# A change to a kernel

A Trainium2 kernel in raw Bass. Each change is traced through the code before it is run; then its result is given, and at the end why.

## The inputs

From the reference program:

~~~python
D_MODEL = 1024
BATCH = 1
SEQ = 256
DEPTH = 1
D_MIX = D_MODEL
N_MIXERS = 4
GROUP_W = D_MIX // N_MIXERS
CONF_KERNEL = 31
CONF_GROUPS = 4
GN_EPS = 1e-5
SCONV_KERNEL = 3
ATT_HEADS = 4
HEAD_DIM = GROUP_W // ATT_HEADS
MOBA_BLOCK = 256
MOBA_TOP_K = 3
Q_BLOCK = 128
LRU_BLOCKS = 4
LRU_BLOCK_W = GROUP_W // LRU_BLOCKS
LRU_CONV = 4
LRU_C = 8.0
D_FF = 4 * D_MODEL
RMS_EPS = 1e-6
CONF_COLS = 2 * GROUP_W
SC_COLS = 3 * GROUP_W
ATT_COLS = 3 * GROUP_W
LRU_COLS = 2 * GROUP_W
IN_COLS = CONF_COLS + SC_COLS + ATT_COLS + LRU_COLS
DEPTH_2 = 2
N_META = 16
N_A_LAYERS = DEPTH_2 // 2
N_B_LAYERS = DEPTH_2 - N_A_LAYERS
POOL_WINDOWS = (2, 4, 8, 16)
POOL_GROUP = D_MODEL // len(POOL_WINDOWS)
SB_HEADS = 16
SB_HEAD_DIM = D_MODEL // SB_HEADS
PEER_HEADS = 8
PEER_N_KEYS = 128
PEER_N_EXPERTS = PEER_N_KEYS * PEER_N_KEYS
PEER_TOPK = 16
PEER_QUERY_DIM = 256
PEER_HALF = PEER_QUERY_DIM // 2
PEER_CHUNK = 16
EPS = 1e-6
_drawn_inputs = setup_inputs
def setup_inputs(seed=0):
    out = dict(first_inputs(seed))
    for name, value in second_inputs(seed + 1).items():
        if name != "x":
            out[name + "_2"] = value
    return out
def setup_inputs(seed=0):
    import zlib
    import numpy as np
    out = dict(_drawn_inputs(seed))
    spreads = {}
    factors = {'conf_dw_b': 2.699,
     'conf_gn_b': 4.446,
     'lru_ba': 8.0,
     'lru_bx': 8.0,
     'norm_mix_2': 6.02,
     'norm_ffn_2': 3.685,
     'kv_norm_2': 6.039,
     'k_norm_2': 8.0,
     'q_norm_2': 8.0}
    for name, (base, spread) in spreads.items():
        noise = np.random.default_rng([zlib.crc32(name.encode()), seed]).standard_normal(out[name].shape)
        drawn = base * np.exp(spread * noise) if base else spread * noise
        out[name] = __import__('jax').numpy.asarray(drawn.astype(out[name].dtype))
    for name, factor in factors.items():
        out[name] = (out[name] * factor).astype(out[name].dtype)
    return out
~~~

## The kernel

This version passes the check below. Parts that the changes do not touch are left out, as marked.

~~~python
import math
from contextlib import ExitStack
import concourse.bass as bass
from concourse import mybir
F32, BF16 = mybir.dt.float32, mybir.dt.bfloat16
I32, U32 = mybir.dt.int32, mybir.dt.uint32
ALU = mybir.AluOpType
ACT = mybir.ActivationFunctionType
X = mybir.AxisListType.X
P = 128
BANK = 512
D = 1024
KD = D // P
T = 256
NT = T // P
META = 16
L = META + T
GW = 256
NC = GW // P
DFF = 4096
CHUNK = 512
FT = CHUNK // P
CONF_K, SC_K, LRU_K = 31, 3, 4
ATT_H, HD = 4, 64
LRU_C = 8.0
EPS, GN_EPS = 1e-6, 1e-5
PH, KEYS, TOPK = 8, 128, 16
EXPERTS = KEYS * KEYS
RING = 8
RING_W = 6
DEEP = 4
NEG = -1.0e30
MASKED = -3.0e38
POOL_GROUPS = 4
V_CONF = 0
V_SC = V_CONF + CONF_K * NC
V_LRUW = V_SC + SC_K * NC
V_DWB = V_LRUW + LRU_K * NC
V_GNG, V_GNB, V_LRUB, V_BA, V_BX, V_LAM = (V_DWB + NC * i for i in range(1, 7))
V_CHAN = V_LAM + NC
G_PREMIX, G_PREMLP, G_MIX0, G_KV, G_MIX1 = (V_CHAN + KD * i for i in range(5))
V_GAIN = 5 * KD
V_K = V_CHAN + V_GAIN
V_Q = V_K + 1
VECS = V_Q + 1
def program(nc, x, pre_mix_g, w_in, conf_dw_w, conf_dw_b, conf_gn_g, conf_gn_b, sconv_w, lru_conv_w,
            lru_conv_b, lru_wa, lru_ba, lru_wx, lru_bx, lru_lam, w_out, post_mix_g, pre_mlp_g, mlp_w1,
            mlp_w2, post_mlp_g, meta_tokens, norm_mix, norm_ffn, pool_w, pool_scale, kv_norm, w_kv,
            k_norm, w_q, q_norm, w_o, peer_wq, peer_keys, peer_uv, out):
    ctx = ExitStack()
    with ctx:
        def sb(name, shape, dt=F32):
            return ctx.enter_context(nc.sbuf_tensor(name, shape, dt))
        named, count = {}, {}
        def S(name):
            if name not in named:
                named[name] = nc.alloc_semaphore(name=name)
                count[name] = 0
            return named[name]
        def forget(kept):
            gone = [name for name in named if name not in kept]
            nc.clear_and_free_semaphores([named.pop(name) for name in gone])
            for name in gone:
                del count[name]
            nc.all_engine_barrier()
        def step(engine, instruction, signals):
            instruction.then_inc(S(signals), 1)
            count[signals] += 1
            engine.wait_ge(S(signals), count[signals])
        W = 16912
        big = sb("big", [P, W + 16384])
        h = sb("residual", [P, 3, D])
        hn = sb("normed", [P, NT, D])
        ua = sb("ua", [P, 18 * 256])
        sc = sb("sc", [P, 17 * 256])
        gb = sb("gain_rows", [P, 2, D])
        vec = sb("vectors", [P, VECS])
        ident = sb("ident", [P, P])
        group_mean = sb("group_mean", [P, P])
        zeros = sb("zeros", [P, P], BF16)
        eps_col = sb("eps", [P, 1])
        half_col = sb("half", [P, 1])
        stats = sb("stats", [P, 12])
        lam_s = sb("softplus_lam", [P, 6 * NC])
        lam8 = sb("minus_8_softplus", [P, NC])
        att_m = sb("att_m", [P, 2 * ATT_H])
        att_s = sb("att_s", [P, 2 * ATT_H])
        placed = sb("placed", [P, RING, 32])
        sel32 = sb("sel32", [P, 32])
        sel16 = sb("sel16", [P, META])
        head_sums = sb("head_sums", [P, 24])
        ratio = sb("ratio", [P, POOL_GROUPS, META])
        ratio_i = sb("ratio_i", [P, META], I32)
        work = sb("work", [P, 3, 256])
        ints = sb("ints", [P, 2, TOPK], I32)
        half_v = sb("half_v", [P, 2, TOPK])
        half_i = sb("half_i", [P, 2, TOPK], U32)
        half_f = sb("half_f", [P, 2, TOPK])
        best = sb("best", [P, DEEP, TOPK])
        best_at = sb("best_at", [P, TOPK], U32)
        pos_f = sb("pos_f", [P, 2, TOPK])
        picked = sb("picked", [P, 2, TOPK])
        expert = sb("expert", [P, DEEP, TOPK], U32)
        neg_best = sb("neg_best", [P, DEEP])
        gate = sb("gate", [P, DEEP, TOPK])
        gate_sum = sb("gate_sum", [P, DEEP])
        dots = sb("dots", [P, 2, TOPK])
        weight = sb("weight", [P, TOPK])
        iota16 = sb("iota16", [P, TOPK])
        iota16_i = sb("iota16_i", [P, TOPK], I32)
        ps = ctx.enter_context(nc.psum_tensor("ps", [P, 8 * BANK], F32))
        def bank(b, n=1):
            return ps[:, BANK * b:BANK * (b + n)]
        def cut(ap, lo, a, b):
            return ap[:, lo:lo + a * b].rearrange("p (a b) -> p a b", a=a)
        win = [cut(big, 4096 * c, KD, CHUNK) for c in range(5)]
        wout = cut(big, 5 * 4096, KD, D)
        tail = 28672
        alibi = cut(big, tail, ATT_H, 384)
        soft = cut(big, tail + 1536, ATT_H, 384)
        bd = big[:, tail + 3072:tail + 3584].rearrange("p (w c n) -> p w c n", w=2, c=NC)
        alibi_i = big[:, tail + 3584:tail + 3968].bitcast(I32)
        probs_t = cut(big, 0, ATT_H, 384)
        r_s, i_s, a_s, th_s, b_s = (cut(big, 1536 + 512 * i, NC, T) for i in range(5))
        sg, ub, uc, uq, uk, uv, gg, xc, gd = (cut(ua, 512 * i, NC, T) for i in range(9))
        zpad = cut(sc, 0, NC, CONF_K - 1 + T)
        spad = cut(sc, 572, NC, SC_K - 1 + T)
        xpad = cut(sc, 1088, NC, LRU_K - 1 + T)
        conv = cut(sc, 1606, NC, T)
        ht = cut(sc, 2118, KD, T)
        yt = hn[:, :, :].rearrange("p t (a n) -> p (t a) n", n=T)
        tmp = sc[:, 0:2048].rearrange("p (t n) -> p t n", t=NT)
        lam = [lam_s[:, NC * i:NC * (i + 1)] for i in range(6)]
        vrows = gb[:, 1, 0:P]
        grows = gb[:, 1, P:2 * P]
        w1b = [cut(big, 4096, KD, CHUNK), cut(big, 8192, KD, CHUNK)]
        w2b = [cut(big, 12288, FT, D), cut(big, 0, FT, D)]
        h2t = cut(ua, 0, KD, T)
        relu = cut(sc, 0, 2, T)
        act2 = cut(sc, 512, 4, T)
        KV0 = META + P
        keys_t0 = gb[:, :, :].rearrange("p a (j n) -> p (a j) n", n=KEYS)
        hnt = cut(big, 6144, KD, L)
        pooled = cut(big, 7168, KD, L)
        poolw = cut(big, 4096, 2 * POOL_GROUPS, GW)
        scale_row, ffn0_row = big[:, 12288:13312], big[:, 0:1024]
        ffn0_rows = big[:, 9344:10368]
        query_rows = [big[:, 2048:3072], big[:, 3072:4096]]
        band, before = cut(ua, 2048, POOL_GROUPS, P), cut(ua, 2560, POOL_GROUPS, META)
        meta_before, meta_band = (cut(ua[0:META], 2624 + 64 * i, POOL_GROUPS, META) for i in range(2))
        hnm = ua[0:META, 2752:2752 + D]
        meta_t, meta_pooled = (cut(ua, 3776 + P * i, KD, META) for i in range(2))
        spread = ua[0:META, 4032:4032 + P]
        meta_poolw = hn[:, :, :].rearrange("p t (a n) -> p (t a) n", n=GW)
        meta_keys = hn[:, :, :].rearrange("p t (j n) -> p (t j) n", n=KEYS)
        meta_scale, meta_gain = gb[0:META, 0, :], sc[0:META, 1536:1536 + D]
        meta_rows = sc[0:META, 2560:2560 + D]
        meta_bank, meta_banks = bank(6), bank(6, 2)
        UP_BANKS = 2
        meta_q = sc[:, 3584:3584 + BANK]
        HEAD = P + META
        q_meta = cut(big, W + 2048, 2, PH * HEAD)
        meta_x, meta_sum = big[:, W + 4608:W + 4608 + D], big[:, W + 5632:W + 5632 + D]
        meta_ring = [big[:, W + 8192 + D * i:W + 8192 + D * (i + 1)] for i in range(RING)]
        qt = cut(ua, 0, 2 * PH, L)
        scores = cut(sc, 0, 2 * PH + 1, 256)
        wq_peer = cut(big, W, KD, 2 * D)
        unseen, seen = big[:, 16512:16512 + L], big[:, 16784:16784 + P]
        ring_w = [big[:, W + D * i:W + D * (i + 1)] for i in range(RING_W)]
        kv_in = [cut(big, W + 6144, KD, META + P), cut(big, W + 6144, KD, P)]
        att_y = cut(big, W + 6144, KD, P)
        raw, sq, rows_n = (big[:, W + 7296 + D * i:W + 7296 + D * (i + 1)] for i in range(3))
        raw_m, kn_m = (big[0:HD, W + 10368 + BANK * i:W + 10368 + BANK * (i + 1)] for i in range(2))
        rows_m = big[0:META, W + 10368:W + 11392]
        Z = (META + P, L)
        tanh = [cut(big, W + 10368, 4, z) for z in Z]
        keep = [cut(big, W + 11456, 4, z + 1) for z in Z]
        wt = cut(big, W + 12548, 2, 4 * P)
        q_in = cut(big, W + 12548, KD, P)
        wt_meta = cut(big, W + 13572, 2, 2 * P)
        qt1 = cut(big, W + 10368, 2 * PH, P)
        k_t, q_t = cut(ua, 0, KD, L), cut(ua, KD * L, KD, P)
        v_meta = gb[0:META, 1, :]
        keys_t1 = cut(sc, 0, 2 * PH, KEYS)
        ring_at = [8320, 10368, 12416, 14464, 2048, 4096, 0]
        early_slot, late_slot = hn[:, :, :].rearrange("p t d -> p (t d)"), big[:, W + 14336:W + 16384]
        X_TILES = [(P, t, META + P * t) for t in range(NT)]
        META_TILE = (META, NT, 0)
        def normed(t):
            return (ffn0_rows, hn[:, 1, :])[t]
        def tile_banks(t):
            return bank(2 * t, 2)
        def act_squares(act, rows, t, tag, scratch):
            step(act, nc.scalar.activation(scratch[0:rows], h[0:rows, t, :], ACT.Square,
                                           accum_out=stats[0:rows, t:t + 1]), "act_order")
            act_root_mean(act, rows, t, tag)
        def act_root_mean(act, rows, t, tag):
            step(act, nc.scalar.activation(stats[0:rows, 6 + t:7 + t], stats[0:rows, t:t + 1], ACT.Sqrt, scale=1.0 / D,
                                           bias=eps_col[0:rows]), tag + "_std")
        def dve_inverse_rms(dve, n, rows, t, tag):
            dve.wait_ge(S(tag + "_std"), n + 1)
            step(dve, nc.vector.reciprocal(stats[0:rows, 9 + t:10 + t], stats[0:rows, 6 + t:7 + t]), "dve_order")
        def ffn0_transposes(pe, t):
            pe.wait_ge(S("ffn0_normed"), t + 1)
            for k in range(KD):
                last = nc.tensor.transpose(bank(4 * t + k // 4)[:, P * (k % 4):P * (k % 4 + 1)],
                                           normed(t)[:, P * k:P * (k + 1)], ident[:])
            last.then_inc(S("ffn0_t"), 1)
        def ffn0_transposes_out(dve, t):
            at = first_column(t)
            dve.wait_ge(S("ffn0_t"), t + 1)
            for j in range(2):
                nc.vector.tensor_copy(hnt[:, 4 * j:4 * j + 4, at:at + P], cut(bank(4 * t + j), 0, 4, P))\
                    .then_inc(S("ffn0_t_out"), 1)
        QUADS = 4
        TOK = P // QUADS
        def tile_units(layer, t):
            return [(layer, t, g, half) for g in range(QUADS) for half in range(2)]
        UNITS = tile_units(0, 0) + tile_units(0, 1) + tile_units(1, 0) + tile_units(1, 1)
        L0_UNITS = 16
        META_UNIT = len(UNITS)
        SPLIT, SLOTS = TOPK * L0_UNITS, TOPK * len(UNITS)
        SLOT_MOVES = 7 * TOPK
        def first_column(t):
            return META + P * t
        def opens_group(u):
            return u == 0 or UNITS[u][:3] != UNITS[u - 1][:3]
        def closes_group(u):
            return u + 1 == len(UNITS) or opens_group(u + 1)
        def group_of(u):
            return sum(opens_group(i) for i in range(u + 1)) - 1
        def slots_done(engine, name, n):
            layer = 0 if n <= SPLIT else 1
            engine.wait_ge(S(f"{name}{layer}"), n - SPLIT * layer)
        def pair_row(n):
            if n % RING == RING - 1:
                return early_slot if n < SLOT_MOVES else late_slot
            at = ring_at[n % RING]
            return big[:, at:at + 2 * D]
        def loaded(n):
            return S(f"pair{n % RING}_loaded{n // SPLIT}")
        def loads_of(n):
            return 16 * (n % SPLIT // RING + 1)
        rows_x = bank(2, 2)
        def ffn0_norm(dve, t):
            dve_inverse_rms(dve, t, P, t, "ffn0")
            step(dve, nc.vector.scalar_tensor_tensor(normed(t), h[:, t, :], stats[:, 9 + t:10 + t], ffn0_row,
                                                     ALU.mult, ALU.mult), "ffn0_normed")
        SCORE_ORDER = [0, 1, 2, 3, 4, 5, 6, 7, 8, 10, 12, 14, 9, 11, 13, 15]
        def query_rows_pe(pe, half):
            if half:
                pe.wait_ge(S("ffn0_scores_out"), 1)
            for b in range(2):
                at = D * half + BANK * b
                for k in range(KD):
                    last = nc.tensor.matmul(bank(6 + b), hnt[:, k, META:META + P], wq_peer[:, k, at:at + BANK],
                                            start=(k == 0), stop=(k == KD - 1))
                last.then_inc(S("q_rows_done"), 1)
        def query_rows_act(act, half):
            for b in range(2):
                act.wait_ge(S("q_rows_done"), 2 * half + b + 1)
                nc.scalar.activation(query_rows[half][:, BANK * b:BANK * (b + 1)], bank(6 + b), ACT.Copy)\
                    .then_inc(S("q_rows"), 1)
        def query_columns_pe(pe, half):
            if half:
                pe.wait_ge(S("q0_out"), 2)
            for b in range(2):
                pe.wait_ge(S("q_rows"), 2 * half + b + 1)
                for c in range(4):
                    hp = 4 * b + c
                    last = nc.tensor.transpose(bank(4 + b)[:, P * c:P * (c + 1)],
                                               query_rows[half][:, P * hp:P * (hp + 1)], ident[:])
                last.then_inc(S("q0_t"), 1)
        def query_columns_to(half, b):
            return qt[:, PH * half + 4 * b:PH * half + 4 * b + 4, META:META + P], cut(bank(4 + b), 0, 4, P)
        def query_columns_act(act, half, b):
            act.wait_ge(S("q0_t"), 2 * half + b + 1)
            to, psum = query_columns_to(half, b)
            nc.scalar.activation(to, psum, ACT.Copy).then_inc(S("q0_out"), 1)
        def query_columns_dve(dve, half, b):
            dve.wait_ge(S("q0_t"), 2 * half + b + 1)
            to, psum = query_columns_to(half, b)
            nc.vector.tensor_copy(to, psum).then_inc(S("q0_out"), 1)
        def late_query_pe(pe, hp):
            at = first_column(1)
            if hp >= 2:
                pe.wait_ge(S("ffn0_q_out"), hp - 1)
            for k in range(KD):
                last = nc.tensor.matmul(bank(4 + hp % 2)[:, 0:P], wq_peer[:, k, P * hp:P * (hp + 1)],
                                        hnt[:, k, at:at + P], start=(k == 0), stop=(k == KD - 1))
            last.then_inc(S("ffn0_q_done"), 1)
        def late_query_act(act, hp):
            at = first_column(1)
            act.wait_ge(S("ffn0_q_done"), hp + 1)
            nc.scalar.activation(qt[:, hp, at:at + P], bank(4 + hp % 2)[:, 0:P], ACT.Copy).then_inc(S("ffn0_q_out"), 1)
        def scores0_pe(pe, n, q_ready=0):
            m = nc.tensor
            _, t, g, half = UNITS[SCORE_ORDER[n]]
            to = bank(6 + n % 2)
            if n < PH:
                pe.wait_ge(S("q0_out"), 2 * half + 2)
            else:
                pe.wait_ge(S("ffn0_q_out"), q_ready)
            if n >= 2:
                pe.wait_ge(S("ffn0_scores_out"), n - 1)
            for p in range(2):
                at = first_column(t) + TOK * g
                for j in range(QUADS):
                    hp = 2 * (QUADS * half + j) + p
                    last = m.matmul(to[TOK * j:TOK * (j + 1), P * p:P * (p + 1)], qt[:, hp, at:at + TOK],
                                    keys_t0[:, hp, :], start=True, stop=True)
            last.then_inc(S("ffn0_scores_done"), 1)
        def scores0_act(act, n):
            act.wait_ge(S("ffn0_scores_done"), n + 1)
            nc.scalar.activation(scores[:, SCORE_ORDER[n], :], bank(6 + n % 2)[:, 0:256], ACT.Copy)\
                .then_inc(S("ffn0_scores_out"), 1)
        def peer_head_pe(pe):
            ffn0_transposes(pe, 0)
            pe.wait_ge(S("ffn0_t_out"), 2)
            pe.wait_ge(S("peer_wq0_loaded"), 32)
            query_rows_pe(pe, 0)
            query_columns_pe(pe, 0)
            pe.wait_ge(S("keys0_loaded"), 16)
            scores0_pe(pe, 0)
            query_rows_pe(pe, 1)
            query_columns_pe(pe, 1)
            scores0_pe(pe, 1)
            pe.wait_ge(S("h1"), 2)
            unit_rows(pe, 0)
            for n in range(2, PH):
                scores0_pe(pe, n)
            ffn0_transposes(pe, 1)
        def peer_head_act(act):
            act.wait_ge(S("h1"), 1)
            act_squares(act, P, 0, "ffn0", ua[:, 0:D])
            query_rows_act(act, 0)
            query_columns_act(act, 0, 0)
            scores0_act(act, 0)
            act.wait_ge(S("h1"), 2)
            act_squares(act, P, 1, "ffn0", sc[:, 1024:2048])
            query_rows_act(act, 1)
            for b in range(2):
                query_columns_act(act, 1, b)
            for n in range(1, PH):
                scores0_act(act, n)
        LATE_QUERIES = 4
        def late_queries_pe(pe, x):
            hp = x - LATE_QUERIES
            if hp == 0:
                pe.wait_ge(S("ffn0_t_out"), 4)
            if 0 <= hp < 2 * PH:
                late_query_pe(pe, hp)
                if hp in (9, 11, 13, 15):
                    scores0_pe(pe, PH + (hp - 9) // 2, PH)
            if 2 * PH <= hp < 2 * PH + QUADS:
                scores0_pe(pe, PH + QUADS + hp - 2 * PH, 2 * PH)
        def late_queries_act(act, x):
            hp = x - LATE_QUERIES
            if 0 <= hp < 2 * PH:
                late_query_act(act, hp)
                if hp in (9, 11, 13, 15):
                    scores0_act(act, PH + (hp - 9) // 2)
            if 2 * PH <= hp < 2 * PH + QUADS:
                scores0_act(act, PH + QUADS + hp - 2 * PH)
        META_SCORES = 16
        def score_slot(u):
            return u if u < L0_UNITS else META_SCORES if u == META_UNIT else PH + u % PH
        def scores_ready(dve, u):
            if u == META_UNIT:
                return
            if u < L0_UNITS:
                dve.wait_ge(S("ffn0_scores_out"), SCORE_ORDER.index(u) + 1)
            else:
                _, t, _, half = UNITS[u]
                dve.wait_ge(S("f_scores_out"), 2 * t + half + 1)
        def route(dve, u, stage):
            v = nc.vector
            meta = u == META_UNIT
            at, layer = (0, 0) if meta else (u % DEEP, UNITS[u][0])
            row = 2.0 if meta else 1.0
            w0, w1, w2 = (work[:, i, :] for i in range(3))
            square = [P, TOPK, TOPK]
            def done(instruction):
                dve.drain()
            def top16(values, index, source, rest):
                done(v.max(values[:, 0:8], source))
                done(v.max_index(index[:, 0:8], values[:, 0:8], source))
                done(v.match_replace(rest, values[:, 0:8], source, MASKED))
                done(v.max(values[:, 8:16], rest))
                done(v.max_index(index[:, 8:16], values[:, 8:16], rest))
            if stage < 2:
                if stage == 0:
                    scores_ready(dve, u)
                part = slice(P * stage, P * (stage + 1))
                top16(half_v[:, stage, :], half_i[:, stage, :], scores[:, score_slot(u), part], w1[:, part])
            if stage == 2:
                v.tensor_scalar(half_f[:, 0, :], half_i[:, 0, :], row * KEYS, float(layer * EXPERTS),
                                ALU.mult, ALU.add)
                v.tensor_scalar(half_f[:, 1, :], half_i[:, 1, :], row, None, ALU.mult)
                sums = w2.rearrange("p (i j) -> p i j", i=TOPK)
                done(v.tensor_tensor(sums, half_v[:, 0, :].unsqueeze(2).broadcast_to(square),
                                     half_v[:, 1, :].unsqueeze(1).broadcast_to(square), ALU.add))
                top16(best[:, at, :], best_at[:], w2, w0)
            if stage == 3:
                v.tensor_scalar(neg_best[:, at:at + 1], best[:, at, 0:1], -1.0, None, ALU.mult)\
                    .then_inc(S("meta_best_ready" if meta else "best_ready"), 1)
                v.tensor_scalar(ints[:, 0, :], best_at[:].bitcast(I32), 4, None, ALU.logical_shift_right)
                done(v.tensor_scalar(ints[:, 1, :], best_at[:].bitcast(I32), TOPK - 1, None, ALU.bitwise_and))
                done(v.tensor_copy(pos_f[:], ints[:]))
                both = [P, 2 * TOPK, TOPK]
                flat = work[:, 0:2, :].rearrange("p w (i j) -> p (w i) j", i=TOPK)
                halves = work[:, 0:2, :].rearrange("p w (i j) -> p w i j", i=TOPK)
                done(v.tensor_tensor(flat, pos_f[:, :, :].rearrange("p w i -> p (w i)").unsqueeze(2).broadcast_to(both),
                                     iota16[:].unsqueeze(1).broadcast_to(both), ALU.is_equal))
                done(v.tensor_tensor(halves, halves, half_f[:, :, :].unsqueeze(2).broadcast_to([P, 2, TOPK, TOPK]), ALU.mult))
                done(v.tensor_reduce(picked[:, :, :].rearrange("p w i -> p (w i)"), flat, X, ALU.add))
                if meta:
                    done(v.tensor_tensor(expert[:, 0, :], picked[:, 0, :], picked[:, 1, :], ALU.add))
                    done(v.tensor_scalar(picked[:, 0, :], picked[:, 0, :], 1.0, None, ALU.add))
                    done(v.tensor_tensor(expert[:, 1, :], picked[:, 0, :], picked[:, 1, :], ALU.add)
                         .then_inc(S("meta_experts_ready"), 1))
                    return
                if u >= DEEP:
                    slots_done(dve, "v_used", TOPK * (u - DEEP + 1))
                done(v.tensor_tensor(expert[:, at, :], picked[:, 0, :], picked[:, 1, :], ALU.add)
                     .then_inc(S("experts_ready"), 1))
        EARLY = {(0, 0): (1, (2,)), (0, 1): (1, (3,)), (0, 2): (2, (0,)), (0, 3): (2, (1,)), (1, 0): (2, (2,)),
                 (1, 1): (2, (3,)), (1, 2): (3, (0, 1)), (1, 3): (3, (2,)), (2, 0): (3, (3,)), (2, 1): (4, (0, 1)),
                 (2, 2): (4, (2,)), (2, 3): (4, (3,))}
        LATE = {(15, 0): (16, (0, 1, 2)), (15, 1): (16, (3,)), (15, 3): (17, (0, 1)), (16, 0): (17, (2,)), (16, 1): (17, (3,)),
                (16, 2): (18, (0, 1)), (16, 3): (18, (2, 3)), (22, 3): (24, (0, 1)), (23, 0): (24, (2, 3)),
                (23, 2): (25, (0, 1)), (23, 3): (25, (2, 3))}
        def routes_at(dve, s, j):
            placed_by_hand = {u for u, _ in EARLY.values()} | {u for u, _ in LATE.values()}
            regular = (j,) if s + 2 < len(UNITS) and s + 2 not in placed_by_hand else ()
            u, stages = EARLY.get((s, j)) or LATE.get((s, j)) or (s + 2, regular)
            for stage in stages:
                route(dve, u, stage)
        def meta_gpsimd(pool):
            rows = peer_uv.rearrange("l e (w d) -> (l e w) d", w=2)
            for n in range(2 * TOPK):
                if n == 0:
                    pool.wait_ge(S("meta_experts_ready"), 1)
                if n >= RING:
                    pool.wait_ge(S("meta_row_used"), n - RING + 1)
                nc.gpsimd.indirect_dma_start(
                    out=meta_ring[n % RING], out_offset=None, in_=rows,
                    in_offset=bass.IndirectOffsetOnAxis(ap=expert[:, n // TOPK, n % TOPK:n % TOPK + 1], axis=0))\
                    .then_inc(S(f"meta_row{n % RING}_loaded"), 16)
        def peer_gpsimd(pool):
            rows = peer_uv.rearrange("l e d -> (l e) d")
            for n in range(SLOTS):
                if n % TOPK == 0:
                    pool.wait_ge(S("experts_ready"), n // TOPK + 1)
                if n == 4:
                    pool.wait_ge(S("q0_t"), 4)
                if n == 6:
                    pool.wait_ge(S("ffn0_normed"), 2)
                if n == RING - 1:
                    pool.wait_ge(S("ffn0_t"), 2)
                if n == SLOT_MOVES + RING - 1:
                    pool.wait_ge(S("ffn0_q_done"), 2 * PH)
                if n >= RING:
                    slots_done(pool, "v_used", n - RING + 1)
                nc.gpsimd.indirect_dma_start(
                    out=pair_row(n), out_offset=None, in_=rows,
                    in_offset=bass.IndirectOffsetOnAxis(ap=expert[:, n // TOPK % DEEP, n % TOPK:n % TOPK + 1], axis=0))\
                    .then_inc(loaded(n), 16)
        def unit_rows(pe, u):
            _, t, g, _ = UNITS[u]
            at = first_column(t) + TOK * g
            if u:
                slots_done(pe, "dots_done", TOPK * u)
            for k in range(KD):
                to = bank(2 + k // 4)[:, P * (k % 4):P * (k % 4 + 1)]
                for j in range(QUADS):
                    last = nc.tensor.matmul(to[TOK * j:TOK * (j + 1), :], hnt[:, k, at:at + TOK], ident[:],
                                            start=True, stop=True)
            last.then_inc(S("rows_ready"), 1)
# ... lines 480 to 493 left out
        def dots_of(dve, u, ks):
            if ks[0] == 0 and opens_group(u):
                dve.wait_ge(S("rows_ready"), group_of(u) + 1)
            for k in ks:
                n = TOPK * u + k
                row = pair_row(n)[:, 0:D]
                dve.wait_ge(loaded(n), loads_of(n))
                nc.vector.tensor_tensor_reduce(out=row, in0=row, in1=rows_x, scale=1.0, scalar=0.0,
                                               op0=ALU.mult, op1=ALU.add, accum_out=dots[:, u % 2, k:k + 1])\
                    .then_inc(S(f"dots_done{UNITS[u][0]}"), 1)
        def gates_exp(act, u):
            at = u % DEEP
            act.wait_ge(S("best_ready"), u + 1)
            nc.scalar.activation(gate[:, at, :], best[:, at, :], ACT.Exp, bias=neg_best[:, at:at + 1],
                                 accum_out=gate_sum[:, at:at + 1]).then_inc(S("gates_exp"), 1)
        def gates_of(dve, u):
            v = nc.vector
            at = u % DEEP
            dve.wait_ge(S("gates_exp"), u + 1)
            v.reciprocal(gate_sum[:, at:at + 1], gate_sum[:, at:at + 1])
            dve.drain()
            v.tensor_scalar(gate[:, at, :], gate[:, at, :], gate_sum[:, at:at + 1], None, ALU.mult)\
                .then_inc(S("gates_ready"), 1)
            if u >= 2:
                slots_done(dve, "weights_ready", TOPK * (u - 1))
        def slot_weight(act, n):
            a = nc.scalar
            u, k = n // TOPK, n % TOPK
            to = placed[:, n % RING, :]
            slots_done(act, "dots_done", n + 1)
            if n >= RING:
                slots_done(act, "v_used", n - RING + 1)
            a.activation(to, sel32[:], ACT.Gelu, scale=dots[:, u % 2, k:k + 1])
            if k == 0:
                act.wait_ge(S("gates_ready"), u + 1)
            act.drain()
            a.activation(to, to, ACT.Copy, scale=gate[:, u % DEEP, k:k + 1]).then_inc(S(f"weights_ready{UNITS[u][0]}"), 1)
        def add_group(dve, u):
            v = nc.vector
            _, t, g, _ = UNITS[u]
            group = group_of(u)
            slots_done(dve, "v_used", TOPK * (u + 1))
            for par in range(2):
                for half in range(2):
                    r = 2 * TOK * par + TOK * half
                    to = h[TOK * g:TOK * (g + 1), t, BANK * half:BANK * (half + 1)]
                    last = v.tensor_tensor(to, to, bank(group % 2)[r:r + TOK, :], ALU.add)
                dve.drain()
            last.then_inc(S("tile_out"), 1)
# ... lines 543 to 585 left out
        def peer_tensor(pe):
            units = len(UNITS)
            for s in range(units):
                for j in range(4):
                    x = 4 * s + j
                    late_queries_pe(pe, x)
                    for q in range(4):
                        for t in range(NT):
                            for piece in ((0, 1), (2, 3), (4,), ())[q]:
                                attend_pe(pe, t, x - ATTEND[t], piece)
                        if (j, q) == (3, 3) and s + 1 < units and opens_group(s + 1):
                            unit_rows(pe, s + 1)
                        slot_value(pe, 4 * x + q)
        ATTEND = (34, 66)
        AT_Q, AT_QT = 2, 5
        AT_K, AT_KT, AT_V = 4, 7, 6
        AT_LOOP = (9, 8)
        AFTER = 4
        CHUNKS = 48
        ONE = {"a_normed": 2, "a_t": 2, "a_inputs": 5, "a_raw": 2, "a_sums": 2, "a_roots": 2, "a_scaled": 2, "a_qt": 2,
# ... lines 606 to 608 left out
        C_Q, C_K, C_V, C_O, C_P = 0, 8, 16, 24, 32
        def share(at, i):
            return range(4 * (i - at), 4 * (i - at) + 4) if 0 <= i - at < 2 else range(0)
        def attend_tiles(t):
            return [X_TILES[0], META_TILE] if t == 0 else [X_TILES[1]]
        def product_done(engine, t, chunk):
            engine.wait_ge(S("w_used"), CHUNKS * t + chunk + KD)
# ... lines 616 to 690 left out
            def transpose_weights(n):
                pe.wait_ge(S("a_w"), ONE["a_w"] * t + n + 1)
                if n:
                    pe.wait_ge(S("a_wt_out"), ONE["a_wt_out"] * t + n)
                for e in range(2):
                    w = tanh[t][:, 2 * (n % 2) + e, :]
                    m.transpose(bank(6 + e)[0:META, 2 * P:3 * P], w[:, 0:META], ident[:])
                    for c in range(t + 1):
                        last = m.transpose(bank(6 + e)[:, P * c:P * (c + 1)], w[:, META + P * c:META + P * (c + 1)], ident[:])
                last.then_inc(S("a_wt"), 1)
# ... lines 701 to 854 left out
            def weights_out(n):
                act.wait_ge(S("a_wt"), ONE["a_wt"] * t + n + 1)
                if n >= 2:
                    act.wait_ge(S("a_pv"), ONE["a_pv"] * t + n - 1)
                width = 2 * P * (t + 1)
                both = cut(bank(6, 2), 0, 2, BANK)
                a.activation(wt_meta[0:META, n % 2, :].rearrange("p (e n) -> p e n", e=2), both[0:META, :, 2 * P:3 * P],
                             ACT.Copy, scale=0.5)
                a.activation(wt[:, n % 2, 0:width].rearrange("p (e n) -> p e n", e=2), both[:, :, 0:P * (t + 1)], ACT.Copy,
                             scale=0.5).then_inc(S("a_wt_out"), 1)
# ... lines 865 to 900 left out
        def attend_y_act(act, t, i):
            n = i - AT_LOOP[t] - 2
            if 0 <= n < KD:
                act.wait_ge(S("a_pv"), ONE["a_pv"] * t + n + 1)
                nc.scalar.activation(att_y[:, n, :], bank(4 + n % 2)[:, 3 * P:4 * P], ACT.Copy).then_inc(S("a_y_out"), 1)
# ... lines 906 to 1034 left out
                def const(instruction):
                    step(pool, instruction, "constants_ready")
# ... lines 1037 to 1116 left out
                def chain(instruction):
                    step(dve, instruction, "dve_order")
                def rms(squares, var, std):
                    dve.wait_ge(S(squares), NT)
                    step(dve, v.tensor_scalar(stats[:, 2:4], stats[:, 0:2], 1.0 / D, EPS, ALU.mult, ALU.add), var)
                    dve.wait_ge(S(std), 1)
                    chain(v.reciprocal(stats[:, 6:8], stats[:, 4:6]))
# ... lines 1124 to 1255 left out
                def project(pair, b):
                    chunk, at = pair // 2, (pair % 2) * 2
                    pe.wait_ge(S(f"w_in{chunk}_loaded"), 16)
                    for c in range(NC):
                        for k in range(KD):
                            last = m.matmul(bank(b)[:, T * c:T * (c + 1)],
                                            win[chunk][:, k, P * (at + c):P * (at + c + 1)],
                                            ht[:, k, :], start=(k == 0), stop=(k == KD - 1))
                    last.then_inc(S("u_done"), 1)
# ... lines 1265 to 1328 left out
        CHUNKS_MLP, STEPS_MLP = DFF // CHUNK, DFF // P
        with nc.Block() as block:
# ... lines 1331 to 1382 left out
                def band_step(instruction):
                    step(pool, instruction, "bands_ready")
                def band_tables(tables):
                    for i in range(POOL_GROUPS):
                        w = 2 ** (i + 1)
                        for to, cols, own, apart in tables:
                            band_step(g.memset(to[:, i, :], 1.0 / w))
                            if own:
                                band_step(g.affine_select(out=to[:, i, :], in_=to[:, i, :], compare_op=ALU.is_ge, fill=0.0,
                                                          base=0, pattern=[[1, cols]], channel_multiplier=-1))
                            band_step(g.affine_select(out=to[:, i, :], in_=to[:, i, :], compare_op=ALU.is_ge, fill=0.0,
                                                      base=w - 1 - apart, pattern=[[-1, cols]], channel_multiplier=1))
# ... lines 1395 to 1449 left out
            def _(dve):
# ... lines 1451 to 1468 left out
                def pool_norm(n, rows, t, to):
                    dve_inverse_rms(dve, n, rows, t, "pool")
                    step(dve, v.tensor_scalar(to, h[0:rows, t, :], stats[0:rows, 9 + t:10 + t], None, ALU.mult), "pool_normed")
                def scaled(t):
                    dve_inverse_rms(dve, t, P, t, "m")
                    step(dve, v.scalar_tensor_tensor(tmp[:, t, :], bank(2 * t, 2), stats[:, 9 + t:10 + t], gb[:, 1, :],
                                                     ALU.mult, ALU.mult), "dve_order")
                def added(t):
                    step(dve, v.tensor_tensor(h[:, t, :], h[:, t, :], tmp[:, t, :], ALU.add), "x2")
                def pooled_out(t, j):
                    dve.wait_ge(S("pool_done"), 2 * t + j + 1)
                    at = first_column(t)
                    gain = vec[:, G_MIX0 + 4 * j:G_MIX0 + 4 * j + 4].unsqueeze(2).broadcast_to([P, 4, P])
                    v.tensor_tensor(pooled[:, 4 * j:4 * j + 4, at:at + P], cut(bank(6 + j), 0, 4, P), gain, ALU.mult)\
                        .then_inc(S("pooled"), 1)
                def add_mixed(t):
                    dve.wait_ge(S("mixed"), t + 1)
                    step(dve, v.tensor_tensor(tmp[:, t, :], tile_banks(t), scale_row, ALU.mult), "dve_order")
                    step(dve, v.tensor_tensor(h[:, t, :], h[:, t, :], tmp[:, t, :], ALU.add), "h1")
# ... lines 1488 to 1518 left out
                    dve.wait_ge(S(f"meta_row{n % RING}_loaded"), 16 * (n // RING + 1))
                    v.tensor_tensor_reduce(out=meta_ring[n % RING], in0=meta_ring[n % RING], in1=meta_x, scale=1.0, scalar=0.0,
                                           op0=ALU.mult, op1=ALU.add, accum_out=dots[:, 0, n:n + 1])\
                        .then_inc(S("meta_row_used"), 1)
                dve.wait_ge(S("meta_exp"), 1)
                step(dve, v.reciprocal(gate_sum[:, 0:1], gate_sum[:, 0:1]), "dve_order")
                step(dve, v.tensor_scalar(gate[:, 0, :], gate[:, 0, :], gate_sum[:, 0:1], None, ALU.mult), "dve_order")
                dve.wait_ge(S("meta_gelu"), 1)
                step(dve, v.tensor_tensor(weight[:], weight[:], gate[:, 0, :], ALU.mult), "dve_order")
                for k in range(TOPK):
                    n = TOPK + k
                    dve.wait_ge(S(f"meta_row{n % RING}_loaded"), 16 * (n // RING + 1))
                    row, scale = meta_ring[n % RING], weight[:, k:k + 1]
                    if k:
                        dve.wait_ge(S("meta_row_used"), n)
                        last = v.scalar_tensor_tensor(meta_sum, row, scale, meta_sum, ALU.mult, ALU.add)
                    else:
                        last = v.tensor_scalar(meta_sum, row, scale, None, ALU.mult)
                    last.then_inc(S("meta_row_used"), 1)
                dve.wait_ge(S("meta_summed"), 1)
                step(dve, v.tensor_tensor(meta_h, meta_h, meta_banks[0:META], ALU.add), "meta_out")
                dve.wait_ge(S("gain1_loaded"), 16)
                scaled(0)
                added(0)
                scaled(1)
                pool_norm(1, P, 0, hn[:, 0, :])
                added(1)
                pooled_out(0, 0)
                pool_norm(2, P, 1, hn[:, 1, :])
                pooled_out(0, 1)
                dve.wait_ge(S("scale_loaded"), 16)
                add_mixed(0)
                pooled_out(1, 0)
                pooled_out(1, 1)
                dve.wait_ge(S("ffn0_gain_loaded"), 16)
                ffn0_norm(dve, 0)
                ffn0_transposes_out(dve, 0)
                add_mixed(1)
                query_columns_dve(dve, 0, 1)
                peer_vector(dve)
            @block.tensor
            def _(pe):
                m = nc.tensor
                def seed(b, start):
                    return m.matmul(cut(bank(b), 0, 4, P), zeros[:], zeros[:].unsqueeze(1).broadcast_to([P, 4, P]),
                                    start=start, stop=not start)
                for b in range(4):
                    last = seed(b, True)
                last.then_inc(S("down_done"), FT)
                pe.wait_ge(S("h2_t"), 4)
                def up(q):
                    c = q // FT
                    if q % FT == 0:
                        pe.wait_ge(S(f"w1_{c % 2}_loaded"), 16 * (c // 2 + 1))
                    pe.wait_ge(S("up_bank_free"), q + 1)
                    for k in range(KD):
                        last = m.matmul(bank(4 + q % UP_BANKS)[:, 0:T], w1b[c % 2][:, k, P * (q % FT):P * (q % FT + 1)],
                                        h2t[:, k, :], start=(k == 0), stop=(k == KD - 1))
                    last.then_inc(S("up_done"), 1)
                def down(q):
                    c = q // FT
                    if q % FT == 0:
                        pe.wait_ge(S(f"w2_{c % 2}_loaded"), 16 * (c // 2 + 1))
                    pe.wait_ge(S("hidden_ready"), q + 1)
                    for t in range(NT):
                        for half in range(2):
                            last = m.matmul(bank(2 * t + half), act2[:, q % FT, P * t:P * (t + 1)],
                                            w2b[c % 2][:, q % FT, BANK * half:BANK * (half + 1)],
                                            start=False, stop=False)
                    last.then_inc(S("down_done"), 1)
                def meta_pe(q):
                    if q == 1:
                        pe.wait_ge(S("meta_band_ready"), 1)
                        pe.wait_ge(S("pool_normed"), 1)
                        for k in range(KD):
                            last = m.matmul(meta_bank[:, META * k:META * (k + 1)], hnm[:, P * k:P * (k + 1)],
                                            meta_band[:, k // 2, :], start=True, stop=True)
                        last.then_inc(S("meta_pool_done"), 1)
                    if q == 2:
                        pe.wait_ge(S("meta_poolw_loaded"), 16)
                        pe.wait_ge(S("meta_pooled"), 1)
                        for k in range(KD):
                            last = m.matmul(meta_banks[0:META, GW * (k // 2):GW * (k // 2 + 1)], meta_pooled[:, k, :], meta_poolw[:, k, :],
                                            start=(k % 2 == 0), stop=(k % 2 == 1))
                        last.then_inc(S("meta_mixed"), 1)
                    if q == 5:
                        pe.wait_ge(S("meta_normed"), 1)
                        for k in range(KD):
                            last = m.transpose(meta_bank[:, META * k:META * (k + 1)], meta_rows[:, P * k:P * (k + 1)],
                                               ident[0:META, 0:META])
                        last.then_inc(S("meta_t"), 1)
                    if q == 6:
                        pe.wait_ge(S("meta_t_out"), 1)
                        pe.wait_ge(S("peer_wq0_loaded"), 16)
                        for k in range(KD):
                            for j in range(QUADS):
                                last = m.matmul(bank(7)[TOK * j:TOK * j + META, :], meta_t[:, k, :],
                                                wq_peer[:, k, BANK * j:BANK * (j + 1)], start=(k == 0), stop=(k == KD - 1))
                        last.then_inc(S("meta_q_done"), 1)
                    if q == 7:
                        pe.wait_ge(S("meta_q"), QUADS)
                        for c in range(4):
                            last = m.transpose(bank(6)[:, P * c:P * (c + 1)],
                                               meta_q[:, P * c:P * (c + 1)], ident[:])
                        last.then_inc(S("meta_q_t"), 1)
                    if q == 8:
                        pe.wait_ge(S("meta_q_out"), 4)
                        pe.wait_ge(S("meta_keys_loaded"), 16)
                        for p in range(2):
                            for head in range(PH):
                                last = m.matmul(bank(7)[:, P * p:P * (p + 1)], q_meta[:, p, P * head:P * (head + 1)],
                                                meta_keys[:, 2 * head + p, :], start=(head == 0), stop=(head == PH - 1))
                        last.then_inc(S("meta_scores_done"), 1)
                    if q == 10:
                        pe.wait_ge(S("spread_ready"), 1)
                        pe.wait_ge(S("meta_scores_out"), 1)
                        for c in range(2):
                            last = m.matmul(bank(6 + c), spread, meta_rows[:, BANK * c:BANK * (c + 1)], start=True, stop=True)
                        last.then_inc(S("meta_x_done"), 1)
                    if q == 25:
                        pe.wait_ge(S("meta_row_used"), 2 * TOPK)
                        pe.wait_ge(S("meta_x"), 1)
                        for c in range(2):
                            last = m.matmul(bank(6 + c)[0:META], sel16[:], meta_sum[:, BANK * c:BANK * (c + 1)],
                                            start=True, stop=True)
                        last.then_inc(S("meta_summed"), 1)
                up(0)
                for q in range(STEPS_MLP):
                    if q + 1 < STEPS_MLP:
                        up(q + 1)
                    meta_pe(q)
                    down(q)
                for b in range(4):
                    last = seed(b, False)
                last.then_inc(S("mlp_done"), 1)
                def pool_sums(t):
                    earlier, apart = (hnm, meta_before) if t == 0 else (hn[:, 0, :], before)
                    for k in range(KD):
                        cols = slice(P * k, P * (k + 1))
                        to = bank(6 + k // 4)[:, P * (k % 4):P * (k % 4 + 1)]
                        m.matmul(to, hn[:, t, cols], band[:, k // 2, :], start=True, stop=False)
                        last = m.matmul(to[:, 0:META], earlier[:, cols], apart[:, k // 2, :], start=False, stop=True)
                        if k == 3:
                            last.then_inc(S("pool_done"), 1)
                    last.then_inc(S("pool_done"), 1)
                def pool_products(t):
                    at = first_column(t)
                    for g in range(POOL_GROUPS):
                        pe.wait_ge(S("pooled"), 2 * t + g // 2 + 1)
                        for k in range(2):
                            last = m.matmul(tile_banks(t)[:, GW * g:GW * (g + 1)], pooled[:, 2 * g + k, at:at + P],
                                            poolw[:, 2 * g + k, :], start=(k == 0), stop=(k == 1))
                    last.then_inc(S("mixed"), 1)
                pe.wait_ge(S("bands_ready"), 11 * POOL_GROUPS)
                pe.wait_ge(S("pool_normed"), 2)
                pool_sums(0)
                pe.wait_ge(S("pool_w_loaded"), 16)
                pool_products(0)
                pe.wait_ge(S("pool_normed"), 3)
                pool_sums(1)
                pool_products(1)
                peer_head_pe(pe)
                peer_tensor(pe)
_INS = ["x", "pre_mix_g", "w_in", "conf_dw_w", "conf_dw_b", "conf_gn_g", "conf_gn_b", "sconv_w", "lru_conv_w",
        "lru_conv_b", "lru_wa", "lru_ba", "lru_wx", "lru_bx", "lru_lam", "w_out", "post_mix_g", "pre_mlp_g", "mlp_w1",
        "mlp_w2", "post_mlp_g", "meta_tokens_2", "norm_mix_2", "norm_ffn_2", "pool_w_2", "pool_scale_2", "kv_norm_2",
        "w_kv_2", "k_norm_2", "w_q_2", "q_norm_2", "w_o_2", "peer_wq_2", "peer_keys_2", "peer_uv_2"]
def kernel(**inputs):
    import numpy as np
    import concourse.bacc as bacc
    from concourse.bass_utils import run_bass_kernel_spmd
    nc = bacc.Bacc("TRN2", target_bir_lowering=False, num_devices=1)
    arrays, args = {}, []
    for name in _INS:
        if name == "peer_uv_2":
            a = np.concatenate([np.asarray(inputs["peer_u_2"]), np.asarray(inputs["peer_v_2"])], axis=2)
        else:
            a = np.asarray(inputs[name])
        if name == "peer_keys_2":
            a = a.transpose(0, 4, 1, 2, 3).reshape(a.shape[0], P, 2 * PH * KEYS)
        a = np.ascontiguousarray(a)
        arrays[f"in_{name}"] = a
        args.append(nc.dram_tensor(f"in_{name}", a.shape, mybir.dt.from_np(a.dtype), kind="ExternalInput").ap())
    args.append(nc.dram_tensor("out", (1, T, D), F32, kind="ExternalOutput").ap())
    program(nc, *args)
    return run_bass_kernel_spmd(nc, [arrays], core_ids=[0]).results[0]["out"]
~~~

## The check

Each version is built for the chip and then run in the instruction-level simulator with its race detector on. The run must end, and the outputs must be finite and agree with the reference within bounds. A version can fail by a data race, a semaphore race, a deadlock, NaN or inf, wrong values, a read of memory that it has not written, or a refusal by the build. The simulator fills memory that was never written with NaN and refuses most reads of bytes that still belong to an earlier tile.

## Change 1, to the kernel above

~~~diff
--- before.py
+++ after.py
@@ -315,7 +315,6 @@
             nc.scalar.activation(scores[:, SCORE_ORDER[n], :], bank(6 + n % 2)[:, 0:256], ACT.Copy)\
                 .then_inc(S("ffn0_scores_out"), 1)
         def peer_head_pe(pe):
-            ffn0_transposes(pe, 0)
             pe.wait_ge(S("ffn0_t_out"), 2)
             pe.wait_ge(S("peer_wq0_loaded"), 32)
             query_rows_pe(pe, 0)
@@ -1676,6 +1675,7 @@
                 pool_products(0)
                 pe.wait_ge(S("pool_normed"), 3)
                 pool_sums(1)
+                ffn0_transposes(pe, 0)
                 pool_products(1)
                 peer_head_pe(pe)
                 peer_tensor(pe)
~~~

### Trace

1. Hunk 1 removes `ffn0_transposes(pe, 0)` from the head of `peer_head_pe`. Hunk 2 puts it between `pool_sums(1)` and `pool_products(1)`. It waits on `ffn0_normed` >= 1, reads `normed(0)` = `ffn0_rows` (big 9344:10368), writes banks 0 and 1, and increments `ffn0_t`. `pool_products(1)` reads `pooled` and `poolw`, writes banks 2 and 3, and increments `mixed`.

2. Does the new wait close a cycle? VectorE runs `add_mixed(0)` (`mixed` >= 1, from `pool_products(0)`), then `pooled_out(1, 0)` and `pooled_out(1, 1)` (`pool_done` 3 and 4, from `pool_sums(1)`), then `ffn0_norm(dve, 0)`. All of those producers precede the moved call on TensorE. `ffn0_norm` also needs `ffn0_std` >= 1, and `peer_head_act` supplies it after `h1` >= 1, which `add_mixed(0)` signals. So `ffn0_normed` reaches 1 while `mixed` is still 1. `ffn0_transposes_out(dve, 0)` then gets `ffn0_t` = 1, and `add_mixed(1)` gets `mixed` = 2 from the later products. There is no cycle in the printed lines. The DMA behind `ffn0_gain_loaded` is in omitted lines, so its gate is not known.

3. Do banks 0 and 1 still hold unread products? `add_mixed(0)` reads `tile_banks(0)` = banks 0 and 1 and waits for its own steps before `ffn0_norm` signals `ffn0_normed`. The transposes are therefore ordered after that read. `pool_products(1)` works in banks 2 and 3 while VectorE copies out of banks 0 and 1, so no bank is shared. The tile-1 scaled read of banks 2 and 3 comes earlier on VectorE, and its step is waited on before `pooled_out(0, 0)`, which TensorE waits for.

4. Semaphore counts: `ffn0_t` still receives one increment for tile 0 and later one for tile 1. `ffn0_t_out` still reaches 2 from two copies before `query_rows_pe`. The thresholds used in `peer_head_pe` and `peer_gpsimd` keep their meaning for the transposes themselves.

5. What did the old place of the call also order? Formerly `ffn0_t` = 1 came from a transpose issued after all of `pool_products(1)`. The Trainium skill's TensorE page says MATMULs start and complete in program order, so the old signal implied that the products had finished reading `pooled`. Now the signal precedes those reads. The consumer is `ffn0_transposes_out`, which writes `hnt` with `at` = 16.

6. Addresses, in fp32 columns of `big`: `hnt = cut(big, 6144, KD, L)` spans 6144:8320 and `pooled = cut(big, 7168, KD, L)` spans 7168:9344. They share 7168:8320. Tile-0 writes into `hnt` for block k cover 6144+272k+16 onward for 128 columns. Tile-1 reads of `pooled` for block c cover 7168+272c+144 onward for 128 columns.
   - First trip, k=0: 6160:6288, below `pooled`.
   - k=3: 6976:7104, still below.
   - k=4: 7248:7376 against c=0 at 7312:7440, sharing 7312:7376.
   - k=5: 7520:7648 against c=1 at 7584:7712, sharing 7584:7648.
   - Last, k=7: 8064:8192 against c=3 at 8128:8256, sharing 8128:8192.
   The j=1 copy of `ffn0_transposes_out` thus overwrites 64 columns of each of blocks 0 to 3 of tile 1's pooled values.

7. Does any wait separate them? The copies wait only for `ffn0_t` >= 1 and follow `ffn0_norm` on VectorE. `pool_products(1)` waits for `pooled` >= 3 and 4, both signalled before `ffn0_norm`. It does not wait for `ffn0_t_out`. VectorE's next wait on `mixed` >= 2 is in `add_mixed(1)`, after the copies. Neither side waits for the other, so the VectorE write of `hnt` and the TensorE read of `pooled` are unordered on the same bytes. PSUM separation does not help, since the overlap is in SBUF.

8. Remaining places: `poolw` ends at 6144, exactly where `hnt` starts, so it is untouched. `ffn0_rows` starts at 9344, where `pooled` ends, so that norm output is also clear. The moved transposes use operands already used at the old place, so legality does not change. `ffn0_transposes(pe, 1)` still follows later.

9. Weighing: the unordered pair in step 7 exists on every schedule for the race detector, whichever side happens to be faster. Wrong mixed rows for tile 1 are only a possible consequence. A hang would need an unseen gate on the gain load. The forecast is a data race on `big` 7312:7376 and its three sibling ranges.

Verdict before the run: it fails with a data race (chance of passing: 4 in 100).

### Result

The version failed with a data race.

~~~text
RaceCondition: Single-core race (core 0)
WRITE(big) without proper synchronization with prior op READ(big) which is PE instruction #785, but this WRITE is only synchronized with PE instructions through #784.
Prior Instruction I-10721 :  PE Matmult wait:S[pooled]>=3 out=[dt.float32@ps_set+1024:[[4096, 128], [1, 256]]] in=[dt.float32@big_set+4096:[[33296, 128], [1, 256]], dt.float32@big_set+7312:[[33296, 128], [1, 128]]] start_tensor_calc=True stop_tensor_calc=False tile_size=(128, 128) tile_position=(0, 0) 
Current Instruction I-6957 : DVE TensorCopy out=[dt.float32@big_set+7248:[[33296, 128], [272, 4], [1, 128]]] in=[dt.float32@ps_set+512:[[4096, 128], [1, 512]]]  update:S[ffn0_t_out]++1
~~~

## Trying a fix

Steps 6 and 7 found this pair: the write at `big` 7248 is the `j` = 1 copy of tile 0, and PE #785 reads `pooled` at 7312. The copy needs `mixed` >= 2; a TensorE wait on `ffn0_t_out` would lose the overlap.

~~~diff
--- before.py
+++ after.py
@@ -211,4 +211,6 @@
             dve.wait_ge(S("ffn0_t"), t + 1)
             for j in range(2):
+                if (t, j) == (0, 1):
+                    dve.wait_ge(S("mixed"), NT)
                 nc.vector.tensor_copy(hnt[:, 4 * j:4 * j + 4, at:at + P], cut(bank(4 * t + j), 0, 4, P))\
                     .then_inc(S("ffn0_t_out"), 1)
~~~

The second increment of `mixed` sits on the last matmul of `pool_products(1)`, so all reads of `pooled` precede the `j` = 1 copy. The `j` = 0 copy ends at column 7104, below 7168. Those products need only `pooled` 3 and 4, signalled before `ffn0_norm`, so no printed cycle arises and no count changes. The remaining risk is a left-out wait on `ffn0_t` that relied on the old order; it is likely absent. Chance of passing: 90 in 100.

The patched version passed the check.

The patched version passed, so the wait orders the copy after the reads, and the forecast's guess about left-out waits on `ffn0_t` met no failure; it was not run on a chip. The patch cures the fault and gives up overlap of the `j` = 1 copy with `pool_products(1)`. A TensorE wait on `ffn0_t_out` before `pool_products(1)` would do worse than lose the overlap: the `j` = 1 copy would overwrite part of `pooled` before the products read it.

## Why change 1 failed

The Trainium skill's overview calls unsynchronised concurrent access to one memory a real hazard, and two views of one buffer are one memory. Before the change, program order on TensorE protected these lines: its matmuls start and complete in order, so `ffn0_t` also covered the products' reads of `pooled`. A chip could feed overwritten values into tile 1's products; not run.

The trace in hindsight. Steps 5 to 7 decided it and hold. The recount gives step 6's values, and the pair it leaves out, k=6 against c=2, is 7792:7920 against 7856:7984, again 64 columns. Step 2 left the gate behind `ffn0_gain_loaded` open because its lines are left out. The patched version ran to its end with the transposes still in the moved place, so that gate closes no cycle. No second fault was named.

To carry over. When a signalling instruction is moved ahead of other work on the same in-order engine, list the reads and writes its increment used to cover by program order, and compare their byte ranges (in PSUM, their banks) with what the waiter reads and writes, aliased views of one buffer included. Where they conflict, keep the order that the data needs. Here the overwrite must come after the reads: a wait in the other direction removes the race and still destroys the values.
